# A change to a kernel

A Trainium2 kernel in raw Bass. Each change is traced through the code before it is run; then its result is given, and at the end why.

## The inputs

From the reference program:

~~~python
D_MODEL = 1024
BATCH = 1
SEQ = 256
DEPTH = 2
CHUNK = 64
Q_BLOCK = 128
MLA_HEADS = 8
MLA_NOPE = 64
MLA_ROPE = 32
MLA_V = 64
MLA_Q_RANK = 256
MLA_KV_RANK = 128
ROPE_THETA = 10000.0
CONV_GROUPS = 4
CONV_GROUP_WIDTH = 64
CONV_CH = CONV_GROUPS * CONV_GROUP_WIDTH
CONV_WIDTH = 3
SB_HEADS = 4
SB_HEAD_DIM = 64
SB_WIDTH = SB_HEADS * SB_HEAD_DIM
D_MIX = MLA_HEADS * MLA_V + CONV_CH + SB_WIDTH
IN_SIZES = (MLA_Q_RANK, MLA_KV_RANK, MLA_ROPE,
            CONV_CH, CONV_CH, CONV_CH,
            SB_WIDTH, SB_WIDTH, SB_WIDTH)
IN_COLS = sum(IN_SIZES)
IN_SPLITS = tuple(int(v) for v in np.cumsum(IN_SIZES)[:-1])
PEER_HEADS = 8
PEER_N_KEYS = 128
PEER_N_EXPERTS = PEER_N_KEYS * PEER_N_KEYS
PEER_D_KEY = 256
PEER_HALF = PEER_D_KEY // 2
PEER_TOPK = 16
PEER_TOKEN_BLOCK = 128
LN_EPS = 1e-5
RMS_EPS = 1e-6
DEEPNORM_ALPHA = (2.0 * DEPTH) ** 0.25
DEEPNORM_BETA = (8.0 * DEPTH) ** -0.25
NEG_INF = -1e30
GRID_W = 64
CTX_LEN = 256
HEAD_DIM = 64
N_Q_HEADS = 8
def setup_inputs(seed=0):
    out = dict(first_inputs(seed))
    for name, value in second_inputs(seed + 1).items():
        if name != "x":
            out[name + "_2"] = value
    return out
def setup_inputs(seed=0):
    import zlib
    import numpy as np
    out = dict(_drawn_inputs(seed))
    spreads = {}
    factors = {'q_norm_g': 8.0,
     'kv_norm_g': 8.0,
     'norm_pre_mix_2': 2.801,
     'norm_post_mix_2': 2.749,
     'norm_post_ffn_2': 2.94,
     'sink_2': 64.0}
    for name, (base, spread) in spreads.items():
        noise = np.random.default_rng([zlib.crc32(name.encode()), seed]).standard_normal(out[name].shape)
        drawn = base * np.exp(spread * noise) if base else spread * noise
        out[name] = __import__('jax').numpy.asarray(drawn.astype(out[name].dtype))
    for name, factor in factors.items():
        out[name] = (out[name] * factor).astype(out[name].dtype)
    return out
~~~

## The kernel

This version passes the check below. Parts that the changes do not touch are left out, as marked.

~~~python
import math
from contextlib import ExitStack
import numpy as np
import concourse.bass as bass
from concourse import mybir
P = 128
D = 1024
DC = D // P
S = 256
NT = S // P
LAYERS = 2
ALPHA = (2.0 * LAYERS) ** 0.25
# ... lines 13 to 21 left out
KEYS, TOPK, PH = 128, 16, 8
SETS = 2 * PH
PICKS = PH * TOPK
# ... lines 25 to 33 left out
for _name, _n in (("ident", P), ("ones", P), ("later", P), ("sbmask", P), ("chunkmask", 2 * P),
# ... lines 35 to 39 left out
def constants():
# ... lines 41 to 45 left out
    put("ident", np.eye(P))
# ... lines 47 to 73 left out
def network(nc, d, out):
    f32, u32, i32, bf16 = mybir.dt.float32, mybir.dt.uint32, mybir.dt.int32, mybir.dt.bfloat16
    ALU, ACT, AX = mybir.AluOpType, mybir.ActivationFunctionType, mybir.AxisListType
    ctx = ExitStack()
    with ctx:
        ctx.enter_context(nc.allow_non_contiguous_dma(reason="small vectors and column blocks of weights"))
        def sb(name, shape, dt=f32):
            return ctx.enter_context(nc.sbuf_tensor(name, shape, dt))
# ... lines 82 to 99 stand in the diff
        COLV = sb("COLV", [P, 5, P])
        CACT = sb("CACT", [P, 3 * DC])
        CR = sb("CR", [P, 3, MODC])
        MC = sb("MC", [P, 4, MODC])
# ... lines 104 to 111 left out
        MV = sb("MV", [P, NT, 2])
# ... lines 113 to 115 left out
        RSD = sb("RSD", [P, NT, 2])
# ... lines 117 to 119 left out
        SINK = sb("SINK", [P, 2, 8])
        SE = sb("SE", [P, NT, 8])
        EX = sb("EX", [P, NT, PICKS], u32)
# ... lines 123 to 130 stand in the diff
        WK = sb("WORK", [P, 16384])
        def const(name):
            lo, hi = CONST[name]
            return K_[:, lo:hi]
        ident = const("ident")
        def carve(at, n):
            return WK[:, at:at + n]
# ... lines 138 to 157 left out
        LTT = carve(12800, 3 * S).rearrange("p (c s) -> p c s", c=3)
        GROUPS = 2
        GHEADS, GSETS, GP = PH // GROUPS, SETS // GROUPS, PICKS // GROUPS
# ... lines 161 to 164 left out
        EQ = carve(10240, GP * TOPK)
# ... lines 166 to 168 left out
        TI = carve(12416, GSETS * TOPK).bitcast(u32).rearrange("p (u k) -> p u k", u=GSETS)
        TIF = carve(12544, GSETS * TOPK).rearrange("p (u k) -> p u k", u=GSETS)
        BV = carve(12672, GP).rearrange("p (h k) -> p h k", h=GHEADS)
        BP = carve(12736, GP).bitcast(u32).rearrange("p (h k) -> p h k", h=GHEADS)
# ... lines 173 to 179 stand in the diff
        KTL = carve(3584, 1024).rearrange("p (v s) -> p v s", v=4)
        UF = carve(4608, 1024).rearrange("p (t n) -> p t n", t=NT)
        PF = carve(5632, 2048).rearrange("p (c n) -> p c n", c=4)
# ... lines 183 to 185 left out
        for who, nb in (("l", 4), ("c", 2)):
            at = 8704
            S2_[who] = carve(at, H2 * nb * P).rearrange("p (h n) -> p h n", h=H2)
            at += H2 * nb * P
            PT2_[who] = carve(at, 4 * nb * P).rearrange("p (r b n) -> p r b n", r=4, b=nb)
            at += 4 * nb * P
# ... lines 192 to 200 stand in the diff
        w_passed = sem("w_passed")
        v_step, a_step = sem("v_step"), sem("a_step")
        consts_in, conditions = sem("consts_in"), sem("conditions")
# ... lines 204 to 214 stand in the diff
            return marks[kind, p]
        banks, order = {}, []
        by_count = {"V": 0, "A": 0}
        def wait_full(eng, name):
            n = banks[name][0]
            eng.wait_ge(filled, n + 1)
            return BK[n % RB]
        def wait_empty(eng, *names):
            for name in names:
                _, by, count = banks[name]
                eng.wait_ge(emptied[by], count)
# ... lines 226 to 232 left out
        def columns_order(groups):
            groups = list(groups)
            events = [("mr", groups[0])]
            for before, q in zip(groups, groups[1:]):
                events += [("mr", q), ("mc", before)]
            return events + [("mc", groups[-1])]
        block = ctx.enter_context(nc.Block())
        @block.tensor
        def _(pe):
            passed = [0]
            chunks = []
            def open_bank(name, by):
                n = len(order)
                if n >= RB:
                    wait_empty(pe, order[n - RB])
# ... lines 248 to 250 left out
                return BK[n % RB]
# ... lines 252 to 275 left out
            def transposes(name, by, parts, rows=P):
                b = open_bank(name, by)
                for j, a in enumerate(parts):
                    mm = pe.transpose(b[0:rows, j * P:(j + 1) * P], a, ident)
                mm.then_inc(filled, 1)
            def cols_of(w_, c0, n, k=DC):
# ... lines 282 to 290 left out
            def by_columns(name, by, w, hT):
                b = open_bank(name, by)
                for j in range(2):
                    for k in range(DC):
                        mm = pe.matmul(b[:, j * S:(j + 1) * S], w[:, k, j * P:(j + 1) * P], hT[:, k, :],
# ... lines 296 to 304 stand in the diff
                for kind, q in columns_order(groups):
                    if kind == "mr":
                        at = (0, 3 * D)[q // 4] + (q % 4) * 512
                        pace(beside, 1.25 * groups.index(q))
                        b = open_bank(("mr", p, q), "A")
                        for c in range(2):
                            w = weight(src[:, :, at + c * 256:at + (c + 1) * 256])
                            for k in range(DC):
                                mm = pe.matmul(b[0:nw, c * 256:(c + 1) * 256],
                                               CACT[:, whos[0] * DC + k:whos[-1] * DC + k + 1:DC], w[:, k, :],
                                               start=(k == 0 and c == 0), stop=(k == DC - 1 and c == 1),
                                               skip_group_check=True)
                            last_read(mm, c == 1 and banks["mr", p, q][0] + 1)
                    else:
                        wait_empty(pe, ("mr", p, q))
                        b = open_bank(("mc", p, q), "A")
                        for j in range(4):
                            mm = pe.transpose(b[:, j * nw:(j + 1) * nw], ROWT[0:nw, q % 2, j * P:(j + 1) * P],
                                              ident[0:nw, 0:nw])
                        mm.then_inc(filled, 1)
            def ada_gates(p, aw, gates, halves, beside=None):
                src = aw.rearrange("(k p) n -> p k n", p=P)
                for half in halves:
                    at = (2 * D, 5 * D)[half]
                    for hf in range(2):
                        pace(beside, 10 + 1.25 * (2 * half + hf))
                        bs = [open_bank(("ga", p, who, half, hf), "A") for who in gates]
                        for c in range(2):
                            w = weight(src[:, :, at + hf * 512 + c * 256:at + hf * 512 + (c + 1) * 256])
                            for i, who in enumerate(gates):
                                for k in range(DC):
                                    mm = pe.matmul(bs[i][:, c * 256:(c + 1) * 256],
                                                   CACT[:, who * DC + k:who * DC + k + 1].to_broadcast([P, P]), w[:, k, :],
                                                   start=(k == 0 and c == 0), stop=(k == DC - 1 and c == 1),
# ... lines 339 to 345 left out
            def ada(p, aw, whos, gates, beside=None, groups=range(8)):
                ada_columns(p, aw, whos, groups, beside)
                ada_gates(p, aw, gates, range(2), beside)
# ... lines 349 to 352 left out
                               [XN[:, t, (2 * c2 + j) * P:(2 * c2 + j + 1) * P] for j in range(2) for t in range(NT)])
            def wait_hT(p, i):
                wait_empty(pe, *[("hT", p, i, c2) for c2 in range(4)])
# ... lines 356 to 362 stand in the diff
                def wch(c0, n):
                    return weight(win[:, :, c0:c0 + n])
                w = wch(0, 256)
                wait_hT(p, 0)
                by_tokens(("ql", p), "A", w, 256, HT)
                by_tokens(("kl", p), "A", wch(256, 160), 160, HT)
                for name, c0, by in (("cb", 416, "A"), ("cc", 672, "A"), ("ch", 928, "V"), ("sq", 1184, "A"), ("sk", 1440, "A")):
                    by_columns((name, p), by, wch(c0, 256), HT)
                by_tokens(("sv", p), "A", wch(1696, 256), 256, HT)
# ... lines 372 to 463 left out
                for j in range(4):
# ... lines 465 to 467 left out
                    by_tokens(("mx", p, j), "V", w, 256, HT)
# ... lines 469 to 475 left out
                modulated(p, 2, 2)
                pe.wait_ge(mark("skn", p), 32)
# ... lines 478 to 487 stand in the diff
                    b = open_bank(("ps", p, t, i), "A")
                    for j in range(4):
# ... lines 490 to 492 left out
                for what, n in score_order:
                    if what == "pq":
                        by_columns(("pq", p, n), "A", weight(wq[:, :, n * 256:(n + 1) * 256]), HT)
# ... lines 496 to 499 left out
            def block2(p, l, who, kv_only=False):
# ... lines 501 to 506 left out
                for i, name in enumerate(todo):
# ... lines 508 to 510 left out
                    by_tokens((name, p), "A", w, 256, HT)
# ... lines 512 to 630 left out
            load_rows(d["ada_b"][0][2 * D:3 * D], d["ada_b"][0][5 * D:6 * D])
            block1(0)
            load_rows(d["ln2_g"][0], d["ln2_b"][0])
            ada("b1", d["ada_w"][1], [0], [0], beside=0)
            load_rows(d["ada_b"][1][2 * D:3 * D], d["ada_b"][1][5 * D:6 * D])
            block1(1)
            ada("c0", d["w_ada_2"][0], [1, 2], [1, 2], beside=1, groups=LATE)
            load_rows(d["b_ada_2"][0][2 * D:3 * D], d["b_ada_2"][0][5 * D:6 * D])
# ... lines 639 to 641 left out
            load_rows(d["b_ada_2"][1][2 * D:3 * D], d["b_ada_2"][1][5 * D:6 * D])
# ... lines 643 to 648 left out
        def _(sp):
# ... lines 650 to 654 left out
            for e in stream:
                if e is chunks[NW]:
                    sp.dma_start(X[:, :, :], d["x"][0].rearrange("(t p) n -> p t n", p=P)).then_inc(loaded, 16)
# ... lines 658 to 668 left out
            sp.wait_ge(mark("xu", "l1"), 2)
            sp.dma_start(out[0].rearrange("(t p) n -> p t n", p=P), X[:, :, :]).then_inc(stored, 16)
            sp.wait_ge(stored, 16)
        @block.gpsimd
        def _(gp):
            gp.memset(FENCE[:, :], 0.0)
            gp.wait_ge(mark("cleared", "all"), 1)
            for s, (a, pq, pk, cw) in enumerate((("ada_b", "q_norm_g", "kv_norm_g", "conv_w"),) * 2):
                gp.dma_start(CIN[0:48, s, :], d[a][s].rearrange("(r c) -> r c", c=P)).then_inc(vectors, 16)
                gp.dma_start(CIN[48:50, s, :], d[pq][s].rearrange("(r c) -> r c", c=P)).then_inc(vectors, 16)
                gp.dma_start(CIN[50:51, s, :], d[pk][s].rearrange("(r c) -> r c", c=P)).then_inc(vectors, 16)
                gp.dma_start(CIN[51:57, s, :], d[cw][s].rearrange("w (r c) -> (w r) c", c=P)).then_inc(vectors, 16)
            for s in range(2):
                gp.dma_start(CIN[0:48, 2 + s, :], d["b_ada_2"][s].rearrange("(r c) -> r c", c=P)).then_inc(vectors, 16)
                gp.dma_start(CIN[48:56, 2 + s, :], d["norm_pre_mix_2"][s].rearrange("(r c) -> r c", c=P)).then_inc(vectors, 16)
                gp.dma_start(CIN[56:64, 2 + s, :], d["norm_pre_ffn_2"][s].rearrange("(r c) -> r c", c=P)).then_inc(vectors, 16)
# ... lines 685 to 708 stand in the diff
            n, last = {}, [None]
            def do(ins, s=chain):
                n[s.name] = n.get(s.name, 0) + 1
                ins.then_inc(s, 1)
# ... lines 713 to 728 stand in the diff
                assert n[emptied["A"].name] == banks[name][2] and banks[name][1] == "A", name
            def copy(name, out_, src=None, scale=1.0):
                b = wait_full(act, name)
                free(name, A(out_, b[:, :] if src is None else src(b), ACT.Copy, scale=scale))
# ... lines 733 to 735 left out
            def modulate(p, i, chunks=(1, 3)):
                m, sh = MODS[p], (0 if i == 0 else 16)
                for c2 in chunks:
                    b = wait_full(act, ("hT", p, i, c2))
                    for j in range(2):
                        c = 2 * c2 + j
                        ins = A(HT[:, c, :], b[:, j * S:(j + 1) * S], ACT.Identity,
                                bias=MC[:, m, sh + c:sh + c + 1], scale=MC[:, m, sh + 8 + c:sh + 9 + c])
                        free(("hT", p, i, c2), ins) if j else do(ins)
# ... lines 745 to 749 left out
            def ada_gates(p, gates, halves):
                for half in halves:
                    for hf in range(2):
                        for who in gates:
                            copy(("ga", p, who, half, hf), GA[:, GATES[p, who][half], hf * 512:(hf + 1) * 512])
# ... lines 755 to 758 left out
            def block1(l, alongside):
# ... lines 760 to 796 left out
                for t in range(NT):
                    act.wait_ge(mark("smax", p), t + 1)
                    w = (t + 1) * P
                    for h in range(H1):
                        s_ = S1[:, t * 1024 + h * w:t * 1024 + (h + 1) * w]
                        ins = A(s_, s_, ACT.Exp, bias=MX8[:, t, h:h + 1], accum_out=SUM8[:, t, h:h + 1])
                        do(ins, mark("ex", p)) if h == H1 - 1 else do(ins)
# ... lines 804 to 810 left out
                copy(("cT", p, 1), HT[:, 2:4, :], lambda b: two(b[:, :]))
                events = [("b0", 1, *e) for e in columns_order(range(4, 8))] if l == 0 else [("c0", 2, *e) for e in early[2]]
                for i, first, last in ((3, 0, 1), (4, 1, 3)):
                    for event in events[first:last]:
# ... lines 815 to 817 left out
                    ada_event(*event)
                act.wait_ge(mark("mod", p), 2)
# ... lines 820 to 828 stand in the diff
                        continue
                    t, i = n_
# ... lines 831 to 835 left out
                for t in range(NT):
                    alongside(t)
                    act.wait_ge(mark("tx", p), t + 1)
                    do(A(GW[:, t, :], GW[:, t, :], ACT.Exp), mark("te", p))
                    act.wait_ge(mark("dots", p), t + 1)
                    do(A(ACTS[:, :], ACTS[:, :], ACT.Gelu), mark("gelu", p))
                alongside(NT)
                root(p, 5)
            def block2(p, l, who, kv_only=False):
# ... lines 845 to 869 left out
                for t in range(NT):
# ... lines 871 to 873 left out
                    if t == 0:
                        for i in range(2):
                            copy(("fo", p, i), HT[:, 4 + 2 * i:6 + 2 * i, :], lambda b: two(b[:, :]))
                    for h in range(H2):
                        if h % (H2 // 2) == 0:
                            act.wait_ge(mark("smax", p), 2 * t + h // (H2 // 2) + 1)
                        do(A(S2[:, h, :], S2[:, h, :], ACT.Exp, bias=MX8[:, t, h:h + 1], accum_out=SUM8[:, t, h:h + 1]),
# ... lines 881 to 885 left out
                for i in halves:
                    copy(("cT", p, i), HT[:, 2 * i:2 * i + 2, :], lambda b: two(b[:, :]))
# ... lines 888 to 908 left out
            def context(stage):
                if stage == 0:
                    ada("c0", [1, 2], [1, 2], LATE)
                elif stage == 1:
                    next(c0)
                else:
# ... lines 915 to 917 left out
                    for _ in block2("c1", 1, "c", kv_only=True):
# ... lines 919 to 922 left out
            do(A(CACT[:, :], COLV[:, 4, 0:3 * DC], ACT.Silu), mark("cact", "all"))
# ... lines 924 to 931 left out
            for p, l in (("l0", 0), ("l1", 1)):
                for _ in block2(p, l, "l"):
# ... lines 934 to 940 stand in the diff
            def copy(name, out_, src=None):
                b = wait_full(ve, name)
                free(name, ve.tensor_copy(out_, b[:, :] if src is None else src(b)))
# ... lines 944 to 947 left out
            def stats(p, i, src, eps, rms, parts=None):
# ... lines 949 to 957 left out
                if rms:
                    do(ve.tensor_tensor(VE[:, :, 0], MV[:, :, 0], MV[:, :, 0], ALU.mult))
                    settle()
                    do(ve.scalar_tensor_tensor(out=VE[:, :, 0], in0=VE[:, :, 0], scalar=eps, in1=MV[:, :, 1],
                                               op0=ALU.add, op1=ALU.add), mark("var", p))
                else:
                    do(ve.tensor_scalar(VE[:, :, 0], MV[:, :, 1], eps, None, ALU.add), mark("var", p))
# ... lines 965 to 967 left out
            def normalise(p, i, src, eps, rms, dst, done):
                stats(p, i, src, eps, rms)
                for t in range(NT):
                    if rms:
                        ins = ve.tensor_scalar(dst[:, t, :], src[:, t, :], RSD[:, t, 0:1], None, ALU.mult)
                    else:
                        ins = ve.tensor_scalar(dst[:, t, :], src[:, t, :], MV[:, t, 0:1], RSD[:, t, 0:1],
                                               ALU.subtract, ALU.mult)
                    do(ins, done) if t and done else do(ins)
                settle()
            def modulate(p, i):
                m, sh = MODS[p], (0 if i == 0 else 16)
                for c2 in (0, 2):
                    b = wait_full(ve, ("hT", p, i, c2))
                    for j in range(2):
                        c = 2 * c2 + j
                        ins = ve.tensor_scalar(HT[:, c, :], b[:, j * S:(j + 1) * S], MC[:, m, sh + 8 + c:sh + 9 + c],
                                               MC[:, m, sh + c:sh + c + 1], ALU.mult, ALU.add)
                        free(("hT", p, i, c2), ins) if j else do(ins)
            def finish_mod(p, src_pass, col, half, norm, who):
                m, r, h = MODS[p], (0, 24)[half], half * 16
                wait_empty(ve, *[("mc", src_pass, q) for q in range(4 * half, 4 * half + 4)])
                do(ve.tensor_tensor(MC[:, m, h:h + 8], CR[:, who, h:h + 8], COLV[:, col, r:r + 8], ALU.add))
# ... lines 991 to 1038 left out
            def route(p, l, t, g):
# ... lines 1040 to 1061 left out
                do(ve.tensor_tensor(CD.rearrange("p (h i j) -> p h i j", h=GHEADS, i=TOPK),
                                    tv[:, :, 0, :].unsqueeze(3).to_broadcast(full),
                                    tv[:, :, 1, :].unsqueeze(2).to_broadcast(full), ALU.add))
# ... lines 1065 to 1072 left out
                do(ve.tensor_tensor(GW[:, t, picks].rearrange("p (h k) -> p h k", h=GHEADS), BV,
                                    BV[:, :, 0:1].to_broadcast([P, GHEADS, TOPK]), ALU.subtract),
                   v_step if g < GROUPS - 1 else mark("tx", p))
# ... lines 1076 to 1080 left out
                for e in range(2):
                    do(ve.tensor_tensor(eqn, BF[:, e, :].unsqueeze(2).to_broadcast([P, GP, TOPK]),
                                        const("iota").unsqueeze(1).to_broadcast([P, GP, TOPK]), ALU.is_equal))
# ... lines 1084 to 1086 left out
                    do(ve.tensor_reduce(EF[:, e, :], eqn, AX.X, ALU.add))
                    settle()
                do(ve.scalar_tensor_tensor(out=EF[:, 0, :], in0=EF[:, 0, :], scalar=float(KEYS), in1=EF[:, 1, :],
                                           op0=ALU.mult, op1=ALU.add))
                settle()
                do(ve.tensor_scalar(EX[:, t, picks], EF[:, 0, :], float(l * EXPERTS), None, ALU.add), mark("routed", p))
                yield
            def softmax_weights(p, t):
                w = GW[:, t, :].rearrange("p (h k) -> p h k", h=PH)
                ve.wait_ge(mark("te", p), t + 1)
                do(ve.tensor_reduce(PS8[:, :], w, AX.X, ALU.add))
                settle()
                do(ve.reciprocal(PS8[:, :], PS8[:, :]))
# ... lines 1100 to 1193 stand in the diff
                gs = GATES[p, 0]
                if l == 0:
                    ve.wait_ge(loaded, 16 * 2)
                normalise(p, 1, X, LN_EPS, False, XN, mark("y", p))
# ... lines 1198 to 1200 left out
                def finish_gate(half, bias, s):
                    wait_empty(ve, *[("ga", p, 0, half, hf) for hf in range(2)])
                    g = GA[:, gs[half], :]
                    do(ve.scalar_tensor_tensor(out=g, in0=g, scalar=1.0, in1=bias, op0=ALU.add, op1=ALU.add), s)
                rows_here()
                if l == 0:
                    do(ve.tensor_copy(GA[:, 4, :], ROWS[:, 1, :]))
                else:
                    finish_mod(p, p, l, 1, False, 0)
                    finish_gate(0, ROWS[:, 0, :], v_step)
# ... lines 1211 to 1224 left out
                for w in (1, 2):
                    for j in range(2):
                        do(ve.scalar_tensor_tensor(out=CC[:, j, :], in0=UU[:, j, w:w + S], scalar=tap(w, j), in1=CC[:, j, :],
                                                   op0=ALU.mult, op1=ALU.add))
# ... lines 1229 to 1240 left out
                do(ve.scalar_tensor_tensor(out=VE[:, :, :], in0=VE[:, :, :], scalar=RMS_EPS, in1=MV2[:, :, :, 1],
                                           op0=ALU.add, op1=ALU.add), mark("var", p))
# ... lines 1243 to 1253 left out
                for j in range(2):
                    ins = ve.tensor_scalar(LTT[:, j, :], b[:, j * S:(j + 1) * S], COLV[:, l, 48 + j:49 + j], None, ALU.mult)
# ... lines 1256 to 1300 left out
                for t in range(NT):
                    per, w = 4 // (t + 1), (t + 1) * P
                    for i in range(H1 // per):
                        b = wait_full(ve, ("s", p, t, i))
                        free(("s", p, t, i), ve.scalar_tensor_tensor(
# ... lines 1306 to 1308 left out
                            op0=ALU.mult, op1=ALU.add))
                    settle()
                    do(ve.tensor_reduce(MX8[:, t, :], S1[:, t * 1024:t * 1024 + H1 * w].rearrange("p (h n) -> p h n", h=H1),
                                        AX.X, ALU.max))
# ... lines 1313 to 1330 left out
                for i in (0, 2):
                    copy(("cT", p, i), HT[:, (0, 0, 6)[i]:(0, 0, 6)[i] + 2, :], lambda b: two(b[:, :]))
                for j in range(4):
                    b = wait_full(ve, ("mx", p, j))
                    c = slice(j * 256, (j + 1) * 256)
                    free(("mx", p, j), ve.tensor_tensor(XN[:, :, c], two(b[:, :]), over_tiles(GA[:, gs[0], c], 256), ALU.mult))
                settle()
                do(ve.scalar_tensor_tensor(out=X[:, :, :], in0=X[:, :, :], scalar=ALPHA, in1=XN[:, :, :], op0=ALU.mult, op1=ALU.add))
                settle()
                layer_norm(p, 3)
                normalise(p, 4, X, LN_EPS, False, XN, mark("y", p))
# ... lines 1342 to 1355 stand in the diff
                        do(ve.bn_stats(ST4[:, t, hf, :], X[:, t, hf * 512:(hf + 1) * 512]))
                experts(p, l, alongside, finish)
                layer_norm(p, 5, ST4[:, :, 0:2, :])
            def layer_norm(p, i, parts=None):
                stats(p, i, X, LN_EPS, False, parts)
                rows_here()
                for t in range(NT):
                    do(ve.scalar_tensor_tensor(out=X[:, t, :], in0=X[:, t, :], scalar=MV[:, t, 0:1], in1=ROWS[:, 0, :],
                                               op0=ALU.subtract, op1=ALU.mult))
                settle()
                for t in range(NT):
                    do(ve.scalar_tensor_tensor(out=X[:, t, :], in0=X[:, t, :], scalar=RSD[:, t, 0:1], in1=ROWS[:, 1, :],
                                               op0=ALU.mult, op1=ALU.add), rows_read if t == NT - 1 else v_step)
                settle()
            def block2(p, l, who, kv_only=False):
                S2, PT2, SG, WB = S2_[who], PT2_[who], SG_[who], WB_[who]
                nb = 4 if who == "l" else 2
                xs = X if who == "l" else XC
                if who == "c":
# ... lines 1375 to 1380 left out
                    for op in (ALU.add, ALU.mult):
                        rows_here()
                        for i, gs in enumerate(gates):
                            for half in range(2):
                                do(ve.tensor_tensor(GA[:, gs[half], :], GA[:, gs[half], :], ROWS[:, half, :], op),
                                   rows_read if i == len(gates) - 1 and half else v_step)
                        settle()
                        yield
                gs = GATES[("c0", 2) if p == "c0" else ("c0", 1) if p == "l0" else ("c1", 1)]
# ... lines 1390 to 1422 left out
                for t in range(NT):
# ... lines 1424 to 1445 left out
                    do(ve.tensor_tensor(RS8[:, t, :], SUM8[:, t, :], SE[:, t, :], ALU.add))
# ... lines 1447 to 1454 left out
                if who == "l":
                    copy(("cT", p, 0), HT[:, 0:2, :], lambda b: two(b[:, :]))
# ... lines 1457 to 1463 left out
                def residual(i, g, parts=None, names=None):
# ... lines 1465 to 1467 left out
                    for t in range(NT):
                        for hf in range(2) if names else (0,):
                            c = slice(hf * 512, (hf + 1) * 512) if names else slice(0, D)
                            src = BK[banks[names[2 * t + hf]][0] % RB][:, :] if names else XN[:, t, :]
                            ins = ve.scalar_tensor_tensor(out=XN[:, t, c], in0=src, scalar=RSD[:, t, 0:1], in1=GA[:, g, c],
                                                          op0=ALU.mult, op1=ALU.mult)
                            free(names[2 * t + hf], ins) if names else do(ins)
                    settle()
                    do(ve.tensor_tensor(xs[:, :, :], xs[:, :, :], XN[:, :, :], ALU.add), mark("xu", p))
                    settle()
                residual(2, gs[0], ST4 if who == "l" else None)
# ... lines 1479 to 1489 left out
                if who == "l":
                    for k, name in enumerate(names):
                        do(ve.bn_stats(ST6[:, k // 2, k % 2, :], wait_full(ve, name)[:, :]))
                    residual(4, gs[1], ST6, names)
                else:
                    wait_empty(ve, *names)
# ... lines 1496 to 1503 stand in the diff
                    rounds((0, ROUNDS))
            c0, c1 = block2("c0", 0, "c"), block2("c1", 1, "c", kv_only=True)
            CONTEXT = {1: {0: [c0], 3: [c0], 6: [c0], 8: [c0], 9: [c0], 11: [c0], 14: [c0]},
                       2: {k: [c0] for k in range(1, NF // 2 + 1)},
                       3: {2: [c0], 9: [c1, c1, c1], 11: [c1], 13: [c1]}}
            def context(stage, rounds):
# ... lines 1510 to 1514 left out
                for k, steps in sorted(CONTEXT[stage].items()):
                    rounds((done, k + 1 - done))
# ... lines 1517 to 1519 left out
                if done < ROUNDS:
                    rounds((done, ROUNDS - done))
                if stage == 3:
                    for c in (c0, c1):
                        for _ in c:
# ... lines 1525 to 1527 left out
            for p, l in (("l0", 0), ("l1", 1)):
                for _ in block2(p, l, "l"):
# ... lines 1530 to 1534 left out
def kernel(**inputs):
# ... lines 1536 to 1544 left out
    out = nc.dram_tensor("out_x", (1, S, D), mybir.dt.float32, kind="ExternalOutput").ap()
# ... lines 1546 to 1548 left out
~~~

## The check

Each version is built for the chip and then run in the instruction-level simulator with its race detector on. The run must end, and the outputs must be finite and agree with the reference within bounds. A version can fail by a data race, a semaphore race, a deadlock, NaN or inf, wrong values, a read of memory that it has not written, or a refusal by the build. The simulator fills memory that was never written with NaN and refuses most reads of bytes that still belong to an earlier tile.

## Change 1, to the kernel above

~~~diff
--- before.py
+++ after.py
@@ -82,18 +82,17 @@
         def sem(name):
             return ctx.enter_context(nc.semaphore(name))
         NW, WC = 3, 2048
-        NG, GH = 8, 4
-        NR = 5
+        NS = 10
+        NR = NS - 3
         K_ = sb("consts", [P, NCONST])
         X = sb("X", [P, NT, D])
         XC = sb("XC", [P, NT, D])
         XN = sb("XN", [P, NT, D])
         HT = sb("HT", [P, DC, S])
-        HN = sb("HN", [P, NT, D])
+        HN = sb("HN", [P, D])
         W = sb("W", [P, NW, WC])
         RING = sb("RING", [P, NR, D])
-        ACC = sb("ACC", [P, D])
-        JUNK = ACC[:, :].bitcast(bf16).rearrange("p (e n) -> p e n", e=2)
+        JUNK = sb("JUNK", [P, 2, D], bf16)
         GA = sb("GA", [P, 5, D])
         ROWT = GA[:, 3, :].rearrange("p (q n) -> p q n", q=2)
         ROWS = sb("ROWS", [P, 2, D])
@@ -123,8 +122,6 @@
         GW = sb("GW", [P, NT, PICKS])
         PS8 = sb("PS8", [P, PH])
         ACTS = sb("ACTS", [P, PICKS])
-        IDX = sb("IDX", [P, NG], u32)
-        COL = sb("COL", [P, 2 * NG])
         FENCE = sb("FENCE", [1, 8])
         POS = sb("POS", [P, NT], i32)
         ANG = sb("ANG", [P, 4, NT, RH])
@@ -173,7 +170,7 @@
         BQ = carve(12800, 2 * GP).bitcast(u32).rearrange("p (e k) -> p e k", e=2)
         BF = carve(12928, 2 * GP).rearrange("p (e k) -> p e k", e=2)
         EF = carve(13056, 2 * GP).rearrange("p (e k) -> p e k", e=2)
-        SLOT = [RING[:, s, :] for s in range(NR)] + [carve(16384 - (NG - s) * D, D) for s in range(NR, NG)]
+        SLOT = [RING[:, s, :] for s in range(NR)] + [carve(16384 - (NS - s) * D, D) for s in range(NR, NS)]
         QKV = carve(0, 1536).rearrange("p (t n) -> p t n", t=NT)
         KZN = carve(1536, 1024).rearrange("p (t v n) -> p t v n", t=NT, v=4)
         QT2 = carve(2560, 1024).rearrange("p (c s) -> p c s", c=4)
@@ -192,9 +189,10 @@
             SG_[who] = carve(at, 512).rearrange("p (r n) -> p r n", r=2)
             WB_[who] = carve(at + 512, 512).rearrange("p (c n) -> p c n", c=4)
         GU = carve(0, NF * S).rearrange("p (f s) -> p f s", f=NF)
-        RB = 7
+        RB = 5
         BK = [ctx.enter_context(nc.psum_tensor(f"bank{i}", [P, 512], f32)) for i in range(RB)]
         OB = ctx.enter_context(nc.psum_tensor("obank", [P, 512], f32))
+        HB = ctx.enter_context(nc.psum_tensor("hrows", [P, D], f32))
         filled = sem("filled")
         emptied = {"V": sem("emptied_by_vector"), "A": sem("emptied_by_scalar")}
         w_landed = [sem(f"w_landed{i}") for i in range(NW)]
@@ -204,11 +202,12 @@
         loaded = sem("loaded")
         vectors = sem("vectors")
         rows_landed, rows_read = sem("rows_landed"), sem("rows_read")
-        staged = sem("staged")
         slots_free = sem("slots_free")
-        rows_in = [sem(f"gathered{i}") for i in range(NG)]
+        rows_in = [sem(f"gathered{i}") for i in range(NS)]
         stored = sem("stored")
         marks = {}
+        def gather(l, t, table, k):
+            return ((l * NT + t) * 2 + table) * PICKS + k
         def mark(kind, p):
             if (kind, p) not in marks:
                 marks[kind, p] = sem(f"{kind}_{p}")
@@ -296,9 +295,8 @@
                                        start=(k == 0), stop=(k == DC - 1))
                 last_read(mm, banks[name][0] + 1)
             def pace(beside, k):
-                k = int(k)
                 if beside is not None:
-                    pe.wait_ge(slots_free, 2 * (1 + beside * NT * 2 * (PICKS // NG) + k))
+                    pe.wait_ge(slots_free, gather(beside, 0, 0, 8 * int(k) + 1))
             def ada_columns(p, aw, whos, groups, beside=None):
                 nw = len(whos)
                 src = aw.rearrange("(k p) n -> p k n", p=P)
@@ -356,7 +354,7 @@
             def block1(l):
                 p = f"b{l}"
                 if l == 1:
-                    pace(0, NT * 2 * (PICKS // NG))
+                    pe.wait_ge(slots_free, gather(1, 0, 0, 0))
                 ada_early(l, 0)
                 modulated(p, 0, 1)
                 win = d["w_in"][l].rearrange("(k p) n -> p k n", p=P)
@@ -478,10 +476,11 @@
                 for i in range(4):
                     transposes(("kk", p, i), "A", [SKN[:, (4 * i + j) // 2, j % 2, :] for j in range(4)])
                 wait_hT(p, 2)
-                for t in range(NT):
-                    for hf in range(2):
-                        transposes(("hn", p, t, hf), "A",
-                                   [HT[:, 4 * hf + j, t * P:(t + 1) * P] for j in range(4)])
+                for c in range(DC):
+                    mm = pe.transpose(HB[:, c * P:(c + 1) * P], HT[:, c, 0:P], ident)
+                mm.then_inc(mark("first", p), 1)
+                for hf in range(2):
+                    transposes(("hn", p, hf), "A", [HT[:, 4 * hf + j, P:2 * P] for j in range(4)])
                 wq = d["peer_wq"][l].rearrange("(k p) n -> p k n", p=P)
                 def scores(t, i):
                     wait_empty(pe, ("pq", p, 2 * i), ("pq", p, 2 * i + 1), ("kk", p, i))
@@ -685,24 +684,18 @@
                 gp.dma_start(SINK[:, s, :], d["sink_2"][s].partition_broadcast(P)).then_inc(vectors, 16)
             gp.dma_start(POS[:, :], d["positions"][0].rearrange("(t p) -> p t", p=P)).then_inc(vectors, 16)
             for l in range(LAYERS):
-                p = f"b{l}"
-                for t in range(NT):
-                    for table, first, many in ((0, 0, GP), (0, GP, GP), (1, 0, PICKS)):
+                for t in range(NT):
+                    for table in range(2):
                         rows = d[("peer_u", "peer_v")[table]].rearrange("l e n -> (l e) n")
-                        if table == 0:
-                            gp.wait_ge(mark("routed", p), t * GROUPS + first // GP + 1)
-                        before = (((l * NT + t) * 2 + table) * PICKS + first) // GH
-                        with gp.Fori(0, many // NG) as i:
-                            for hf in range(2):
-                                n = i * 2 + (before + hf)
-                                gp.wait_ge(slots_free, n + 1)
-                                gp.tensor_copy(IDX[:, hf * GH:(hf + 1) * GH],
-                                               EX[:, t, bass.ds(i * NG + (first + hf * GH), GH)]).then_inc(staged, 1)
-                                gp.wait_ge(staged, n + 1)
+                        for k in range(PICKS):
+                            g = gather(l, t, table, k)
+                            if table == 0 and k % GP == 0:
+                                gp.wait_ge(mark("routed", f"b{l}"), t * GROUPS + k // GP + 1)
                                 gp.tensor_tensor(FENCE[:, :], FENCE[:, :], FENCE[:, :], ALU.add)
-                                for s in range(hf * GH, (hf + 1) * GH):
-                                    gp.indirect_dma_start(SLOT[s], None, rows, bass.IndirectOffsetOnAxis(IDX[:, s:s + 1], 0))\
-                                      .then_inc(rows_in[s], 16)
+                            if g >= NS:
+                                gp.wait_ge(slots_free, g - NS + 1)
+                            gp.indirect_dma_start(SLOT[g % NS], None, rows, bass.IndirectOffsetOnAxis(EX[:, t, k:k + 1], 0))\
+                              .then_inc(rows_in[g % NS], 16)
         GATES = {("b0", 0): (0, 1), ("b1", 0): (0, 2), ("c0", 1): (0, 1), ("c0", 2): (3, 4), ("c1", 1): (3, 4)}
         MODS = {"b0": 0, "b1": 0, "c0": 1, "c1": 1, "l0": 2, "l1": 3}
         def stepper(eng, chain):
@@ -713,16 +706,12 @@
                 last[0] = (s, n[s.name])
             def settle():
                 eng.wait_ge(*last[0])
-            def looped(s, times):
-                n[s.name] = n.get(s.name, 0) + times
-                last[0] = (s, n[s.name])
-                return n[s.name] - times
-            return do, settle, looped, n
+            return do, settle, n
         def two(ap):
             return ap.rearrange("p (t n) -> p t n", t=2)
         @block.scalar
         def _(act):
-            do, settle, _, n = stepper(act, a_step)
+            do, settle, n = stepper(act, a_step)
             A = act.activation
             def free(name, ins):
                 do(ins, emptied["A"])
@@ -820,9 +809,8 @@
                 modulate(p, 2)
                 for i in range(4):
                     copy(("kk", p, i), SKT[:, 4 * i:4 * i + 4, :], lambda b: b[:, :].rearrange("p (u n) -> p u n", u=4))
-                for t in range(NT):
-                    for hf in range(2):
-                        copy(("hn", p, t, hf), HN[:, t, hf * 512:(hf + 1) * 512])
+                for hf in range(2):
+                    copy(("hn", p, hf), HN[:, hf * 512:(hf + 1) * 512])
                 for what, n_ in score_order:
                     if what == "pq":
                         copy(("pq", p, n_), PQ[:, 2 * n_:2 * n_ + 2, :], lambda b: two(b[:, :]))
@@ -934,7 +922,7 @@
                     pass
         @block.vector
         def _(ve):
-            do, settle, looped, n = stepper(ve, v_step)
+            do, settle, n = stepper(ve, v_step)
             def free(name, ins):
                 do(ins, emptied["V"])
                 assert n[emptied["V"].name] == banks[name][2] and banks[name][1] == "V", name
@@ -1100,94 +1088,54 @@
                 settle()
                 do(ve.tensor_tensor(w, w, PS8[:, :].unsqueeze(2).to_broadcast([P, PH, TOPK]), ALU.mult))
                 settle()
-            ROUNDS = PICKS // NG
-            gathered = [0]
-            def repeat(times, body):
-                if times == 1:
-                    body(0)
-                else:
-                    with ve.Fori(0, times) as i:
-                        body(i)
-            def dots(t, rounds):
+            ROUNDS = PICKS // 8
+            def dots(p, l, t, rounds):
                 k0, nr = rounds
-                v0, f0 = looped(v_step, 8 * nr), n[slots_free.name]
-                n[slots_free.name] += 2 * nr
-                g0 = gathered[0]
-                gathered[0] += nr
-                def one_round(i):
-                    b = i * 8 + v0
-                    def pick(s):
-                        hf, q = s // GH, s % GH
-                        ve.wait_ge(rows_in[s], (i + g0) * 16 + 16)
-                        if q == 1 and hf:
-                            ve.wait_ge(slots_free, i * 2 + (f0 + 1))
-                        elif s != 1:
-                            ve.wait_ge(v_step, b + (-1, None, 1, 2, 3, None, 4, 5)[s])
-                        ve.scalar_tensor_tensor(out=JUNK[:, s % 2, :], in0=SLOT[s], scalar=1.0, in1=HN[:, t, :],
-                                                op0=ALU.mult, op1=ALU.mult, accum_out=COL[:, s:s + 1])\
-                          .then_inc(v_step if q < GH - 1 else slots_free, 1)
-                    def acts(hf):
-                        ve.tensor_copy(ACTS[:, bass.ds(i * NG + (k0 * NG + hf * GH), GH)],
-                                       COL[:, hf * GH:(hf + 1) * GH]).then_inc(v_step, 1)
-                    for s in range(GH + 2):
-                        pick(s)
-                    acts(0)
-                    for s in range(GH + 2, NG):
-                        pick(s)
-                    ve.wait_ge(v_step, b + 7)
-                    ve.wait_ge(slots_free, i * 2 + (f0 + 2))
-                    acts(1)
-                repeat(nr, one_round)
-            def sums(t, rounds):
+                for k in range(8 * k0, 8 * (k0 + nr)):
+                    g = gather(l, t, 0, k)
+                    ve.wait_ge(rows_in[g % NS], 16 * (g // NS + 1))
+                    if g >= 2:
+                        ve.wait_ge(slots_free, g - 1)
+                    ve.scalar_tensor_tensor(out=JUNK[:, g % 2, :], in0=SLOT[g % NS], scalar=1.0, in1=HB[:, :],
+                                            op0=ALU.mult, op1=ALU.mult, accum_out=ACTS[:, k:k + 1])\
+                      .then_inc(slots_free, 1)
+            def sums(l, t, rounds):
                 k0, nr = rounds
-                v0, f0 = looped(v_step, 7 * nr), n[slots_free.name]
-                n[slots_free.name] += 2 * nr
-                g0 = gathered[0]
-                gathered[0] += nr
-                def one_round(i):
-                    ve.wait_ge(slots_free, i * 2 + f0)
-                    ve.wait_ge(v_step, i * 7 + v0)
-                    ve.tensor_copy(COL[:, NG:2 * NG], ACTS[:, bass.ds(i * NG + k0 * NG, NG)]).then_inc(v_step, 1)
-                    for s in range(NG):
-                        hf, q = s // GH, s % GH
-                        ve.wait_ge(rows_in[s], (i + g0) * 16 + 16)
-                        if s == GH + 1:
-                            ve.wait_ge(slots_free, i * 2 + (f0 + 1))
-                        else:
-                            ve.wait_ge(v_step, i * 7 + (v0 + (1, 1, 2, 3, 4, None, 5, 6)[s]))
-                        acc = ACC[:, :] if s % 2 else HN[:, t, :]
-                        ve.scalar_tensor_tensor(out=acc, in0=SLOT[s], scalar=COL[:, NG + s:NG + s + 1],
-                                                in1=acc, op0=ALU.mult, op1=ALU.add)\
-                          .then_inc(v_step if q < GH - 1 else slots_free, 1)
-                repeat(nr, one_round)
-                ve.wait_ge(slots_free, f0 + 2 * nr)
+                for k in range(8 * k0, 8 * (k0 + nr)):
+                    g = gather(l, t, 1, k)
+                    ve.wait_ge(rows_in[g % NS], 16 * (g // NS + 1))
+                    ve.wait_ge(slots_free, g)
+                    if k == 0:
+                        ins = ve.tensor_scalar(HB[:, :], SLOT[g % NS], ACTS[:, k:k + 1], None, ALU.mult)
+                    else:
+                        ins = ve.scalar_tensor_tensor(out=HB[:, :], in0=SLOT[g % NS], scalar=ACTS[:, k:k + 1], in1=HB[:, :],
+                                                      op0=ALU.mult, op1=ALU.add)
+                    ins.then_inc(slots_free, 1)
             def experts(p, l, alongside, finish):
                 for _ in route(p, l, 0, 0):
                     pass
                 choices = (step for t, g in ((0, 1), (1, 0), (1, 1)) for step in route(p, l, t, g))
                 for t in range(NT):
                     if t == 0:
+                        ve.wait_ge(mark("first", p), 1)
                         for k in range(ROUNDS):
-                            dots(t, (k, 1))
+                            dots(p, l, t, (k, 1))
                             next(choices, None)
                         for _ in choices:
                             pass
                         alongside(0, None)
                     else:
-                        alongside(2 * t, lambda r: dots(t, r))
-                    settle()
+                        do(ve.tensor_copy(HB[:, :], HN[:, :]))
+                        settle()
+                        alongside(2 * t, lambda r: dots(p, l, t, r))
+                    ve.wait_ge(slots_free, gather(l, t, 1, 0))
                     do(ve.tensor_copy(ACTS[:, 0:1], ACTS[:, 0:1]), mark("dots", p))
-                    settle()
-                    do(ve.memset(HN[:, t, :], 0.0))
-                    do(ve.memset(ACC[:, :], 0.0))
                     softmax_weights(p, t)
                     ve.wait_ge(mark("gelu", p), t + 1)
                     do(ve.tensor_tensor(ACTS[:, :], ACTS[:, :], GW[:, t, :], ALU.mult))
                     settle()
-                    alongside(2 * t + 1, lambda r: sums(t, r))
-                    settle()
-                    do(ve.tensor_tensor(HN[:, t, :], HN[:, t, :], ACC[:, :], ALU.add))
-                    settle()
+                    alongside(2 * t + 1, lambda r: sums(l, t, r))
+                    ve.wait_ge(slots_free, gather(l, t, 2, 0))
                     finish(t)
             def block1(l, alongside):
                 p = f"b{l}"
@@ -1342,14 +1290,14 @@
                 if l == 0:
                     finish_mod(p, p, l, 1, False, 0)
                 modulate(p, 2)
-                wait_empty(ve, *[("hn", p, t, hf) for t in range(NT) for hf in range(2)])
+                wait_empty(ve, *[("hn", p, hf) for hf in range(2)])
                 def finish(t):
                     if l == 0 and t == 0:
                         finish_gate(1, GA[:, 4, :], v_step)
                         settle()
-                    do(ve.tensor_tensor(HN[:, t, :], HN[:, t, :], GA[:, gs[1], :], ALU.mult))
-                    settle()
-                    do(ve.scalar_tensor_tensor(out=X[:, t, :], in0=X[:, t, :], scalar=ALPHA, in1=HN[:, t, :],
+                    do(ve.tensor_tensor(HB[:, :], HB[:, :], GA[:, gs[1], :], ALU.mult))
+                    settle()
+                    do(ve.scalar_tensor_tensor(out=X[:, t, :], in0=X[:, t, :], scalar=ALPHA, in1=HB[:, :],
                                                op0=ALU.mult, op1=ALU.add))
                     settle()
                     for hf in range(2):
@@ -1496,8 +1444,6 @@
                     residual(4, gs[1])
                 yield
             do(ve.memset(CIN, 0.0), mark("cleared", "all"))
-            ve.sem_inc(slots_free, 2)
-            n[slots_free.name] = 2
             angles()
             def undivided(stage, rounds):
                 if rounds:
~~~

### Trace

1. The diff in order:
   - Constants: `NS = 10`, `NR = 7`; `HN` becomes `[P, D]`; `RING` has 7 rows; `JUNK` gets its own tensor; `ACC`, `IDX`, `COL` go.
   - `SLOT` has 10 entries, three of them in `WORK`.
   - PSUM: `RB` 7 to 5; new `HB` `[P, 1024]` f32.
   - Semaphores: `staged` goes, `rows_in` has 10; `gather()` numbers the gathers.
   - PE: `pace`, the layer-1 wait, token tile 0 transposed into `HB`, tile 1 through two `hn` banks, `mark("first", p)`.
   - GpSimd: unrolled gathers with offsets straight from `EX`.
   - Scalar: two `hn` copies. Vector: `dots`, `sums`, `experts`, `finish` use `HB`; the seed of `slots_free` goes.

2. Space. PSUM: 5 banks + `obank` 1 + `HB` 4096 B = 2 banks, so 8 of 8. SBUF per partition: `HN` -4096, `RING` +8192, `ACC` -4096, `JUNK` +4096, `IDX` and `COL` -96: net +4000 B. The large printed tensors come to 188416 B: `X`, `XC`, `XN`, `HT` 32768, `HN` 4096, `W` 24576, `RING` 28672, `JUNK` 4096, `GA` 20480, `ROWS` 8192, `WORK` 65536. Against about 212992 B usable, 24576 B remain for `consts` and small tensors, several on lines left out, so the total cannot be formed. What is visible among them is a few KiB.

3. Operands. `dots` takes `SLOT` from SBUF and `HB` from PSUM; `sums` and `finish` likewise have one PSUM tensor input each. Does any instruction take two? `tensor_tensor(HB, HB, GA)` has one, and the copy has none. Every write to `HB` is fp32, which suits the Trainium skill's PSUM page: 4-byte writes, at most one PSUM tensor input for VectorE. GpSimd never touches `HB`. Each transpose writes 128 columns: c = 0..3 in the first bank, 4..7 in the second, none straddling.

4. Slot reuse. Gather g waits `slots_free >= g - 9`. g = 0..9 need no wait. g = 10 goes to slot 0 and waits for 1, the completion of consumer 0. g = 517 uses slot 7 and waits 508, so consumer 507 has read it. The last, g = 1023, uses slot 3 and waits 1014. Consumers wait `16 * (g // 10 + 1)`: g = 0 gives 16, g = 517 gives 832, g = 1023 gives 1648. Can two gathers fill one `rows_in` count? Gather g is issued only after consumer g - 10, which itself waited for that slot's full count. One DMA per slot semaphore is in flight.

5. `slots_free` order. Only VectorE increments it, once per row, in the order table 0 then table 1, t = 0 then 1, l = 0 then 1. That matches `gather`: `(l, 0, 1, 0)` is 128 above `(l, 0, 0, 0)`. The removed seed of 2 was matched to `n + 1`; the new waits carry no such offset.

6. `JUNK` and `HB` hazards. `dots` at g waits `g - 1`, so instructions 0..g-2 finished, including the last user of `JUNK[:, g % 2]`. `sums` at g waits `slots_free >= g`, meaning every earlier row op finished. At k = 0, g = 128: all dots have read `HB` before `tensor_scalar` overwrites it; at k = 1 the wait is 129, so the read-modify-write is serial. After sums, `ve.wait_ge(slots_free, gather(l, t, 2, 0))` gives 256 for t = 0. `finish` settles after both `HB` operations, so the t = 1 copy of `HN` cannot overtake the reader, and its own settle precedes the dots.

7. Who writes `HB` first? PE transposes `HT[:, c, 0:P]` after `wait_hT(p, 2)`, increments `mark("first", p)` on the eighth, and vector waits for 1. The PSUM page says matmuls complete in program order, so the last covers all eight. Could layer 1's transposes strike `finish(1)` of layer 0? PE waits for `slots_free` 512 and later for `hT` banks, two of which vector empties after settled operations on `HB`. The chain holds.

8. `HN` for t = 1: two banks, columns `hf * 512`, blocks `4 * hf + j` from tokens 128..255, in feature order. Scalar copies `kk` then `hn`, the order in which PE opens them; vector waits for both names to be empty. Its layer-0 reader was settled long before layer 1's copies.

9. `ACTS`: `accum_out` now writes it directly. The mark for Gelu comes after `slots_free >= gather(l, t, 1, 0)`, so all 128 columns have landed. The product with `GW` is settled before sums. At t = 1 dots rewrite columns only after every sum of t = 0.

10. `EX` as offset operand. `routed` reaches 1, 2, 3, 4 and is waited at k = 0 and 64. Layer 1 rewrites `EX` after vector has consumed all layer-0 gathers, so no DMA still needs those offsets.

11. `FENCE` on GpSimd. The removed `staged` wait stood between successive fence operations. Now the memset and the eight `tensor_tensor` operations follow one another with no semaphore for `FENCE` itself. Is that a hazard? The tensor is one partition, so one Q7 core does every operation, and the GPSIMD page puts the danger where a different core wrote the bytes; a core starts N+1 once its share of N is finished. By that page the order holds; whether the detector credits it is a residual doubt.

12. Pacing. `pace` waits `512 * beside + 8 * int(k) + 1`. The largest k is 13.75, so 105 of the 128 rows of dots at t = 0. Those run before `alongside(0, None)` and need no later PE result, so this wait ends. The layer-1 wait of 512 equals the total of layer 0.

13. Five ring banks. `open_bank` waits for `order[n - 5]`. Printed simultaneous holdings: four `names` in `residual`, two `ga` banks, four `hT` banks; `mr`/`mc` wait in pairs. All fit in five. Attention orders on omitted lines cannot be checked.

14. `SLOT[7..9]` start at `WORK` 13312, exactly where `EF` ends (13056 + 256) and where slots began before. The context's "c" buffers end at 8704 + 2048 + 1024 + 1024 = 12800, clear of them.

15. Forecast: no fault follows from the printed lines. The riskiest new access is the in-place accumulation in `HB`, closed by `ve.wait_ge(slots_free, g)`. Remaining doubts, in order: the unsynchronised `FENCE` sequence, a tighter bank ring, and 4000 B more SBUF. A pass is expected.

Verdict before the run: it passes the check (chance of passing: 69 in 100).

### Result

The version failed with a data race.

~~~text
RaceCondition: Single-core race (core 0)
READ(FENCE) without proper synchronization with prior op WRITE(FENCE) which is Pool instruction #5, but this READ is only synchronized with Pool instructions through #4.
Prior Instruction I-6349 :  PL Memset out=[dt.float32@FENCE_set:[[8, 1], [1, 8]]] mode=Const constant=0 
Current Instruction I-6369 :  PL TensorTensor wait:S[routed_b0]>=1 out=[dt.float32@FENCE_set:[[8, 1], [1, 8]]] in=[dt.float32@FENCE_set:[[8, 1], [1, 8]], dt.float32@FENCE_set:[[8, 1], [1, 8]]] op=AluOpType.add 
~~~

## Trying a fix

Step 11 raised this sequence but let it stand. The READ is by `TensorTensor` I-6369, the first `gp.tensor_tensor(FENCE[:, :], FENCE[:, :], FENCE[:, :], ALU.add)`; the WRITE is by Memset I-6349, Pool instruction #5, while the reader is synchronised only through #4. Its wait, `routed_b0` >= 1, counts VectorE work. Before the change, each `tensor_copy` into `IDX` incremented `staged` behind the memset, and the fence waited for that count. Removing `staged` set the fault off. The seven later fences read what the preceding one wrote, again with only `routed` waits. The repair here supplies a completion count for `FENCE` itself: the memset and all eight fences increment it, and each fence waits for the preceding value.

~~~diff
--- before.py
+++ after.py
@@ -203,4 +203,5 @@
         vectors = sem("vectors")
         rows_landed, rows_read = sem("rows_landed"), sem("rows_read")
+        staged = sem("staged")
         slots_free = sem("slots_free")
         rows_in = [sem(f"gathered{i}") for i in range(NS)]
@@ -671,5 +672,5 @@
         @block.gpsimd
         def _(gp):
-            gp.memset(FENCE[:, :], 0.0)
+            gp.memset(FENCE[:, :], 0.0).then_inc(staged, 1)
             gp.wait_ge(mark("cleared", "all"), 1)
             for s, (a, pq, pk, cw) in enumerate((("ada_b", "q_norm_g", "kv_norm_g", "conv_w"),) * 2):
@@ -691,6 +692,7 @@
                             g = gather(l, t, table, k)
                             if table == 0 and k % GP == 0:
+                                gp.wait_ge(staged, (l * NT + t) * GROUPS + k // GP + 1)
                                 gp.wait_ge(mark("routed", f"b{l}"), t * GROUPS + k // GP + 1)
-                                gp.tensor_tensor(FENCE[:, :], FENCE[:, :], FENCE[:, :], ALU.add)
+                                gp.tensor_tensor(FENCE[:, :], FENCE[:, :], FENCE[:, :], ALU.add).then_inc(staged, 1)
                             if g >= NS:
                                 gp.wait_ge(slots_free, g - NS + 1)
~~~

The memset makes `staged` 1; the eight fences wait for 1 through 8 and leave it at 9, so every read and write of `FENCE` follows the completion of the previous one. Each count comes from an earlier Pool instruction, so no cycle arises, and one semaphore is added. The remaining risk is a second fault hidden behind this early stop, in the `EX` offsets, the five-bank ring or `HB`; the printed waits cover those, so a pass is likelier than not. Chance of passing: 80 in 100.

The patched version passed the check.

The run confirms that the reported race is gone; the patched version was not run on a chip. The patch cures it by restoring a completion count on `FENCE`, at the price of one semaphore and the waits on it. Nothing else of the change is undone. That the seven later fences needed their waits is not proven, since no run tested them alone. The try says that they stand "with only `routed` waits", but `slots_free` waits also stand between them. Its "the printed waits cover those" goes too far for the five-bank ring: part of the order in which the banks are opened and emptied is on left-out lines, and for that part only the passing run speaks.

## Why change 1 failed

The rule comes from the message: for the detector, program order on Pool does not order a read after a write, and the waits on VectorE's work that stand here do not cover the memset's completion. Before the change, the `staged` wait of the first trip covered the memset too, because the counted copy stood behind it in Pool's program.

Likely only the checker objects: both operations use the same single partition from the same start, hence one Q7 core, and the GPSIMD page puts the danger in bytes another core wrote. No chip run shows this.

The trace in hindsight. Step 11 met the right lines but did not count them as a fault. Its answer, "By that page the order holds", speaks to what a Q7 core does, not to what the detector credits; the detector wants a completion wait. The step left this as "a residual doubt", and step 15 forecast a pass although it ranked that doubt first. The diff showed the evidence: `gp.wait_ge(staged, n + 1)` goes, the `tensor_tensor` after it stays, and the printed waits left before the first one, on `cleared` and `routed`, are on VectorE marks.

Step 14 miscounts: `GP` is 64, so `EF` is 128 words, 13056 to 13184, not to 13312. The slots start at 13312, leaving a 128-word gap, so its conclusion stands. The slot counts in step 4 and the byte total of 4000 in step 2 recount correctly.

To carry over. When a change deletes a semaphore wait, with or without the instruction whose completion it counted, list every later instruction on that engine that the wait also covered. For this checker a Pool read of bytes that an earlier Pool compute instruction wrote needs an explicit drain or a wait that covers the completion of the write, such as one counted on the write itself or on a later Pool compute instruction, even on one partition.
